# A change to a kernel

A Trainium2 kernel in Tile for eight cores. Each change is traced through the code before it is run; then its result is given, and at the end why.

## The inputs

From the reference program:

~~~python
D_MODEL = 1024
BATCH = 1
SEQ = 1024
DEPTH = 1
CHUNK = 64
Q_BLOCK = 128
HEAD_DIM_RWKV = 64
RWKV_DIM = D_MODEL // 2
RWKV_HEADS = RWKV_DIM // HEAD_DIM_RWKV
DECAY_LORA = 64
ICLR_LORA = 64
GATE_LORA = 160
GN_EPS = 64e-5
MLA_HEADS = D_MODEL // 128
Q_LORA = 384
KV_LORA = 256
QK_NOPE = 64
QK_ROPE = 32
V_HEAD = 64
QK_HEAD = QK_NOPE + QK_ROPE
ROPE_THETA = 10000.0
D_FF = 2752
LN_EPS = 1e-5
RMS_EPS = 1e-6
ALPHA = (2.0 * DEPTH) ** 0.25
BETA = (8.0 * DEPTH) ** -0.25
SHIFT_COLS = 3 * RWKV_DIM + DECAY_LORA + ICLR_LORA + GATE_LORA
MLA_COLS = Q_LORA + KV_LORA + QK_ROPE
IN_COLS = SHIFT_COLS + MLA_COLS + 2 * D_MODEL
kernel_name = "hybrid_rwkv7_mla_macaron_deepnorm"
_first_inputs = setup_float32
~~~

The reference program's inputs, by name, type and shape, before any split over the cores:

~~~text
x: bfloat16 [1, 1024, 1024]
ffn1_w1: bfloat16 [1, 1024, 2752]
ffn1_w3: bfloat16 [1, 1024, 2752]
ffn1_w2: bfloat16 [1, 2752, 1024]
ln1_g: bfloat16 [1, 1024]
ln1_b: bfloat16 [1, 1024]
w_in: bfloat16 [1, 1024, 4544]
mu_shift: bfloat16 [1, 1824]
w0: bfloat16 [1, 512]
w_decay_up: bfloat16 [1, 64, 512]
a0: bfloat16 [1, 512]
w_iclr_up: bfloat16 [1, 64, 512]
w_gate_up: bfloat16 [1, 160, 512]
k_k: bfloat16 [1, 512]
k_a: bfloat16 [1, 512]
r_k: bfloat16 [1, 8, 64]
gn_g: bfloat16 [1, 512]
gn_b: bfloat16 [1, 512]
q_norm_g: bfloat16 [1, 384]
w_q_up: bfloat16 [1, 384, 768]
kv_norm_g: bfloat16 [1, 256]
w_kv_up: bfloat16 [1, 256, 1024]
w_up_rwkv: bfloat16 [1, 512, 1024]
w_up_mla: bfloat16 [1, 512, 1024]
w_o: bfloat16 [1, 1024, 1024]
ln2_g: bfloat16 [1, 1024]
ln2_b: bfloat16 [1, 1024]
ffn2_w1: bfloat16 [1, 1024, 2752]
ffn2_w3: bfloat16 [1, 1024, 2752]
ffn2_w2: bfloat16 [1, 2752, 1024]
ln3_g: bfloat16 [1, 1024]
ln3_b: bfloat16 [1, 1024]
~~~

## The kernel

This version passes the check below. Parts that the changes do not touch are left out, as marked.

~~~python
import numpy as np
import ml_dtypes
import concourse.bass as bass
from concourse import mybir
from concourse.replica_groups import get_hbm_peer
from concourse.libnrt import PhysicalAddress, logical_to_physical_core_id, get_dma_mask_from_physical
BF = mybir.dt.bfloat16
F32 = mybir.dt.float32
AF = mybir.ActivationFunctionType
OP = mybir.AluOpType
AX = mybir.AxisListType
POOL = mybir.EngineType.Pool
G8 = [list(range(8))]
D = 1024
FF = 2752
FH = FF // 2
ALPHA = 2.0 ** 0.25
SHIFT = 1824
MLA0 = 1824
# ... lines 20 to 26 stand in the diff
        "ffn1_w1": (None, None, "hbm"),
# ... lines 28 to 30 left out
def _consts():
# ... lines 32 to 36 left out
    def put(name, a):
        a = np.asarray(a, np.float32)
        cols[name] = (sum(p.shape[1] for p in parts), a.shape[1])
        parts.append(a)
    put("bones", (i // 64 == j // 64))
    put("cen", np.eye(n) - (i // 64 == j // 64) / 64.0)
    su, iu = (i < j), (i <= j)
    put("maskcb", np.concatenate([su, iu], 1))
# ... lines 45 to 51 stand in the diff
    mr = np.zeros((n, 64))
    mr[0, :] = -1e30
    put("amaskr", mr)
# ... lines 55 to 65 left out
def kernel(tc, ins, outs):
    nc = tc.nc
    V, S, T, P = nc.vector, nc.scalar, nc.tensor, nc.gpsimd
# ... lines 69 to 74 left out
    I = {k: (ins[k][0] if ins[k].shape[0] == 1 else ins[k]) for k in ins}
    with (
# ... lines 77 to 83 stand in the diff
        def load(t, o, src, nk, ncol):
            v = t[:, o:o + nk * ncol].rearrange("p (k f) -> p k f", k=nk)
            nc.sync.dma_start(out=v, in_=src)
            return v
# ... lines 88 to 94 stand in the diff
        xp = sb.tile([128, D], BF, name="xp", tag="q1")
        ident_t = sb.tile([128, 128], BF, name="ident_t")
        nc.sync.dma_start(out=xo[:], in_=I["x"][bass.ds(par_ * 128, 128), :])
        S.dma_start(out=ident_t[:], in_=id_d[:, :])
        nc.sync.dma_start(out=xp[:], in_=I["x"][bass.ds(128 - par_ * 128, 128), :])
        ident = ident_t[:]
# ... lines 101 to 112 left out
        def C(name):
            a, w = ccol[name]
            return cst[:, a:a + w]
# ... lines 116 to 121 left out
        prm_rows = {}
        for n in ("k_k", "k_a", "r_k", "gn_g", "gn_b", "q_norm_g", "kv_norm_g"):
            src = I[n]
            if n == "r_k":
                src = src.rearrange("h n -> (h n)")
            rows = src.shape[0] // 128
# ... lines 128 to 134 stand in the diff
        nc.sync.dma_start(out=ctab[:], in_=core_d[bass.ds(pid, 1), :, :].rearrange("o p f -> (o p) f"))
# ... lines 136 to 142 left out
        lnp = {}
        def load_ln(n):
            for s in ("g", "b"):
                t = sb.tile([128, D], BF, name="lnp_" + s)
                nc.sync.dma_start(out=t[:], in_=I["%s_%s" % (n, s)].partition_broadcast(128))
                lnp[n + s] = t
        load_ln("ln1")
        win = I["w_in"].rearrange("(k p) f -> p k f", p=128)
        wA = chunk(win[:, :, MLA0:MLA0 + 512], 8, 512)
        s2 = slot()
        wB = load(s2, 0, win[:, :, MLA0 + 512:MLA0 + 672], 8, 160)
        wqu = load(s2, 1280, I["w_q_up"].rearrange("(k p) f -> p k f", p=128), 3, 768)
# ... lines 155 to 166 left out
        wkvu = load(s3, 0, I["w_kv_up"].rearrange("(k p) f -> p k f", p=128), 2, D)
# ... lines 168 to 170 left out
        def rsqrt(out, in_, w, eps):
            t = wk.tile([128, 8], F32, name="rs_t")
            V.tensor_scalar(t[:, 0:w], in_, 1.0, eps, OP.mult, OP.add)
            P.tensor_tensor(out, t[:, 0:w], nh1[:].to_broadcast([128, w]), OP.pow)
        epsg = sb.tile([128, 1], F32, name="epsg")
        P.memset(epsg[:], 64e-5)
        c8l2 = sb.tile([128, 1], F32, name="c8l2")
# ... lines 178 to 202 stand in the diff
        hT = sb.tile([128, 11, 256], BF, name="ffn1_hT", tag="t7")
        j0 = 0
        for a, b, nco in f1:
            for c0 in range(0, nco, 256):
                nw = min(256, nco - c0)
                pa, pb = psum(), psum()
                for w, pt in ((a, pa), (b, pb)):
                    for j in range((nw + 127) // 128):
                        m = min(128, nw - j * 128)
                        for k in range(8):
# ... lines 213 to 237 stand in the diff
                cc.remote_dma(prx[:], pbf[:], remote_sem=cc.sems[0], pid=peer.peer_pid,
                              routing_id=peer.peer_routing_id, dma_engine_mask=peer.peer_dma_mask)
            cc.wait_inc(cc.sems[0], 16, acquire=[prx[:]])
        prm = sb.tile([128, 64], F32, name="prm")
# ... lines 242 to 247 left out
        omu = sb.tile([128, 15], F32, name="omu")
# ... lines 249 to 252 left out
        V.tensor_scalar(der[:, 4:8], prm[:, ka0:ka0 + 4], -0.5, 1.0, OP.mult, OP.add)
        rmask = sb.tile([128, 4, 128], BF, name="rmask")
        P.memset(rmask[:], 1.0)
# ... lines 256 to 283 stand in the diff
        halo = sb.tile([128, 8], BF, name="halo")
        V.tensor_copy(halo[:], hT1[:, :, 128])
        halos = sb.tile([128, 8, 8], BF, name="halos")
        with tc.collective(replica_groups=G8, shared_outs=[halos[:]], sems=1, stream="halo") as cc:
            (recv,) = cc.sems
            cc.remote_dma_broadcast_einops(halos[:], halo[:], remote_sem=recv, repeat="R p f -> S p R f")
            cc.wait_inc(recv, 16, acquire=[halos[:]])
        hsel = sb.tile([128, 8, 8], F32, name="hsel")
        V.tensor_tensor(hsel[:], halos[:], ctab[:, 32:40].unsqueeze(2).to_broadcast([128, 8, 8]), OP.mult)
# ... lines 293 to 320 stand in the diff
        def shift(dst, src, m, mrow):
            t = wk.tile([128, 128], F32, name="sh_t", bufs=4)
# ... lines 323 to 344 stand in the diff
        V.tensor_tensor(kkr[:], kf[:], bc("k_k"), OP.mult)
        S.activation(flat(ksq), flat(kkr), AF.Square)
        lo = sb.tile([128, 3, 128], F32, name="lo")
        pc = psum()
# ... lines 349 to 354 stand in the diff
        V.tensor_scalar(flat(rn), pn[:], 1e-24, None, OP.max)
        S.activation(flat(rn), flat(rn), AF.Ln, scale=65536.0)
        S.activation(flat(rn), flat(rn), AF.Exp, scale=-0.5, bias=c8l2[:])
# ... lines 358 to 382 left out
        V.tensor_tensor_scan(flat(Lc), flat(rmask), flat(lw), 0.0, OP.mult, OP.add)
        eL = sb.tile([128, 4, 129], F32, name="eL")
        P.memset(eL[:, :, 0:1], 1.0)
# ... lines 386 to 393 stand in the diff
        V.tensor_tensor(flat(fk), flat(fk), flat(kf), OP.mult)
        CR = sb.tile([128, 4, 2, 2, 128], BF, name="CR")
        P.memset(CR[0:64, :, 1], 0.0)
# ... lines 397 to 400 left out
        for par in range(2):
            ps_ = slice(par * 64, par * 64 + 64)
            V.tensor_tensor(CR[ps_, :, par, 0, :], kk[ps_], eL[ps_, :, 0:128], OP.mult)
# ... lines 404 to 410 stand in the diff
            for j in range(4):
                p = psum()
# ... lines 413 to 425 stand in the diff
        for g in range(2):
            level(0, g)
# ... lines 428 to 434 stand in the diff
                T.transpose(p[:, i * 128:(i + 1) * 128], Dt[g][:, i, :], ident)
            S.copy(flat(Dm[g]), p[:, 0:512])
        tok = {}
        def token_major(n, src):
            ptt = psum(BF, 1024)
            for j in range(4):
                T.transpose(ptt[:, j * 128:(j + 1) * 128], src[:, j, :], ident)
            t = sb.tile([128, 512], BF, name="tok_" + n)
# ... lines 443 to 449 stand in the diff
                h = 4 * g + i
                j, par = h // 2, h % 2
                T.matmul(p[:, i * 128:i * 128 + 64], lhsT=CR[:, j, par, 0, :], rhs=ident[:, par * 64:par * 64 + 64],
# ... lines 453 to 455 left out
            S.activation(X[:, 4 * g:4 * g + 4].rearrange("p h f -> p (h f)"), p[:], AF.Copy, scale=-1.0)
# ... lines 457 to 469 stand in the diff
                T.matmul(pt[:], lhsT=ident, rhs=flat(Dt[g]), start=True, stop=False)
                for i in range(4):
                    T.matmul(pt[:, i * 128:(i + 1) * 128], lhsT=Z[g][:, i, :], rhs=Dt[g][:, i, :], start=False, stop=(i == 3))
                if l < 5:
                    nm = wk.tile([128, 4, 128], BF, name="Dm%d" % g)
                    pd = psum()
                    T.matmul(pd[:], lhsT=ident, rhs=flat(Dm[g]), start=True, stop=False)
# ... lines 477 to 485 stand in the diff
        W = sb.tile([128, 8, 128], BF, name="W")
# ... lines 487 to 493 stand in the diff
        for g in range(2):
# ... lines 495 to 501 stand in the diff
            for i in range(4):
# ... lines 503 to 505 left out
            (S.copy if g == 0 else V.tensor_copy)(W[:, 4 * g:4 * g + 4].rearrange("p h f -> p (h f)"), pw2[:])
        bT, kT, dP = ft("bT", BF), ft("kT", BF), ft("dP", BF)
# ... lines 508 to 515 stand in the diff
        P.memset(msg[:], 0.0)
# ... lines 517 to 528 left out
        for par in range(2):
# ... lines 530 to 616 stand in the diff
            mx = wk.tile([128, 8], F32, name="mx", bufs=4)
# ... lines 618 to 624 stand in the diff
                    T.matmul(ps_s[:, w - 64:w], lhsT=C("amaskl")[0:96, :], rhs=C("amaskr")[0:96, :], start=False,
# ... lines 626 to 629 left out
                pss.append((ps_s, c0, w))
            if len(pss) == 2:
# ... lines 632 to 654 stand in the diff
            cc.wait_inc(recv, 16, acquire=[orc[:]])
        pg = psum()
        for j in range(4):
# ... lines 658 to 664 stand in the diff
        rk2 = ft("rk2", BF)
# ... lines 666 to 672 stand in the diff
        P.tensor_tensor(gT[:], gT[:], bc("gn_g"), OP.mult)
        RB = ft("RB", BF)
# ... lines 675 to 679 left out
        pRv = pR[:].rearrange("p (j t) -> p j t", j=4)
# ... lines 681 to 708 stand in the diff
                    T.matmul(p[:, i * 128:(i + 1) * 128], lhsT=wum[:, k, d:d + 128], rhs=oT[:, k, :],
# ... lines 710 to 731 left out
        S.activation(flat(yr), flat(yr), AF.Exp, scale=-0.5)
# ... lines 733 to 736 left out
        for g in range(2):
            p = psum()
            for i in range(4):
                d = (4 * g + i) * 128
                for k in range(4):
# ... lines 742 to 751 stand in the diff
                         start=(k == 0), stop=(k == 7))
        u2 = sb.tile([128, D], F32, name="u")
        for c in range(2):
# ... lines 755 to 771 stand in the diff
# ... lines 772 to 784 left out
        for c in range(6):
            a, b, nco = f2[c]
            pa, pb = psum(), psum()
            for w, pt in ((a, pa), (b, pb)):
                for j in range((nco + 127) // 128):
                    m = min(128, nco - j * 128)
# ... lines 791 to 803 stand in the diff
                T.matmul(po[h][:], lhsT=hT[0:m, j, :], rhs=w2c[j // 4][0:m, j % 4, h * 512:(h + 1) * 512],
                         start=(j == 0), stop=(j == 21))
        u3 = sb.tile([128, D], F32, name="u")
# ... lines 807 to 820 stand in the diff
# ... lines 821 to 823 left out
                cc.remote_dma(evv[rank // 4][:, rank % 4, :], ot[:], remote_sem=cc.sems[0], pid=pa0.pnc,
                              routing_id=pa0.rid, dma_engine_mask=get_dma_mask_from_physical(arm.pa.phys, p0))
                if rank == 0:
# ... lines 827 to 835 stand in the diff
~~~

## The check

Each version is built for the chip and then run in the instruction-level simulator with its race detector on. The run must end, and the outputs must be finite and agree with the reference within bounds. A version can fail by a data race, a semaphore race, a deadlock, NaN or inf, wrong values, a read of memory that it has not written, or a refusal by the build. The simulator fills memory that was never written with NaN and refuses most reads of bytes that still belong to an earlier tile. Tile gives a tile its slot at its first write; tiles of one tag take their slots in the order in which the code first writes them, while other ready work may be reordered; a deadlock over slots is found when the kernel is built.

## Change 1, to the kernel above

~~~diff
--- before.py
+++ after.py
@@ -20,7 +20,7 @@
 GATE0 = 2496
 EM05 = float(np.exp(-0.5))
 SCALE = 96.0 ** -0.5
-WBUFS = 5
+WBUFS = 9
 def input_shard_spec():
     return {
         "x": (None, ("core_a", "core_b"), None),
@@ -45,7 +45,7 @@
     for l in range(7):
         b = 1 << l
         m = (i // (2 * b) == j // (2 * b)) & ((i // b) % 2 == 0) & ((j // b) % 2 == 1)
-        put("lv%d" % l, -1.0 * m)
+        put("lv%d" % l, -1.0 * (m if l in (0, 6) else m.T))
     ml = np.zeros((n, n))
     ml[0, :64] = 1.0
     put("amaskl", ml)
@@ -77,7 +77,7 @@
         tc.sbuf_pool(name="sb", bufs=1) as sb,
         tc.sbuf_pool(name="wp", bufs=WBUFS) as wp,
         tc.sbuf_pool(name="wk", bufs=2) as wk,
-        tc.psum_pool(name="ps", bufs=8) as pp,
+        tc.psum_pool(name="ps", bufs=4) as pp,
     ):
         def slot():
             return wp.tile([128, 4096], BF, name="wchunk", tag="w")
@@ -88,7 +88,9 @@
         def chunk(src, nk, ncol):
             return load(slot(), 0, src, nk, ncol)
         def psum(dt=F32, n=512):
-            return pp.tile([128, n], dt, name="psA", tag="a", bufs=8)
+            return pp.tile([128, n], dt, name="psA", tag="a", bufs=4)
+        def psm(dt=F32, n=512):
+            return pp.tile([128, n], dt, name="psM", tag="m", bufs=4)
         def flat(t):
             return t[:].rearrange("p j t -> p (j t)")
         xo = sb.tile([128, D], BF, name="xo", tag="q0")
@@ -128,7 +130,7 @@
             nc.sync.dma_start(out=prow[r0:r0 + rows, :], in_=src.rearrange("(r f) -> r f", f=128))
             prm_rows[n] = (r0, rows)
             r0 += rows
-        brow = sb.tile([1, 2, 512], BF, name="brow")
+        brow = sb.tile([1, 2, 512], BF, name="brow", tag="r2")
         nc.sync.dma_start(out=brow[:, 0, :], in_=I["w0"].rearrange("(r f) -> r f", r=1))
         nc.sync.dma_start(out=brow[:, 1, :], in_=I["a0"].rearrange("(r f) -> r f", r=1))
         ctab = sb.tile([128, 40], F32, name="ctab")
@@ -178,25 +180,28 @@
         P.memset(c8l2[:], 8.0 * float(np.log(2.0)))
         nh1 = sb.tile([128, 1], F32, name="nh1")
         P.memset(nh1[:], -0.5)
-        def ln_stats(u, eps):
+        def layer_norm(u, n, eps, out, tail=None):
             st = wk.tile([128, 2, 6], F32, name="ln_st")
             for c in range(2):
                 V.bn_stats(st[:, c, :], u[:, c * 512:(c + 1) * 512])
             ag = wk.tile([128, 2], F32, name="ln_ag")
             V.bn_aggr(ag[:], st[:].rearrange("p a b -> p (a b)"))
-            rs = wk.tile([128, 2], F32, name="ln_rs")
-            rsqrt(rs[:, 0:1], ag[:, 1:2], 1, eps)
-            V.scalar_tensor_tensor(rs[:, 1:2], ag[:, 0:1], -1.0, rs[:, 0:1], OP.mult, OP.mult)
-            return rs
-        def ln_apply(u, rs, n, out, c):
-            sl = slice(c * 256, (c + 1) * 256)
-            E = P if c == 3 else V
-            S.activation(u[:, sl], u[:, sl], AF.Identity, bias=rs[:, 1:2], scale=rs[:, 0:1])
-            E.tensor_tensor(u[:, sl], u[:, sl], lnp[n + "g"][:, sl], OP.mult)
-            E.tensor_tensor(out[:, sl], u[:, sl], lnp[n + "b"][:, sl], OP.add)
+            rs = wk.tile([128, 1], F32, name="ln_rs")
+            rsqrt(rs[:], ag[:, 1:2], 1, eps)
+            sls = [slice(c * 256, (c + 1) * 256) for c in range(4)]
+            for c in (0, 3, 1, 2):
+                V.scalar_tensor_tensor(u[:, sls[c]], u[:, sls[c]], ag[:, 0:1], lnp[n + "g"][:, sls[c]], OP.subtract, OP.mult)
+            for c in (0, 3, 1, 2):
+                if c == 3:
+                    S.activation(u[:, sls[c]], u[:, sls[c]], AF.Identity, scale=rs[:])
+                    P.tensor_tensor(out[:, sls[c]], u[:, sls[c]], lnp[n + "b"][:, sls[c]], OP.add)
+                else:
+                    V.scalar_tensor_tensor(out[:, sls[c]], u[:, sls[c]], rs[:], lnp[n + "b"][:, sls[c]], OP.mult, OP.add)
+                if tail:
+                    tail(c, sls[c])
         xT = sb.tile([128, 8, 256], BF, name="xT", tag="t4")
         for i, src in enumerate((xo, xp)):
-            pt = psum(BF, 1024)
+            pt = psm(BF, 1024)
             for k in range(8):
                 T.transpose(pt[:, k * 128:(k + 1) * 128], src[:, k * 128:(k + 1) * 128], ident)
             (V.tensor_copy if i == 0 else S.copy)(xT[:, :, i * 128:(i + 1) * 128], pt[:].rearrange("p (k t) -> p k t", k=8))
@@ -213,25 +218,25 @@
                             T.matmul(pt[0:m, j * 256:(j + 1) * 256], lhsT=w[:, k, c0 + j * 128:c0 + j * 128 + m],
                                      rhs=xT[:, k, :], start=(k == 0), stop=(k == 7))
                 m, n = min(128, nw), (nw + 127) // 128
-                si = wk.tile([128, 512], F32, name="ffn_si", tag="si", bufs=2)
+                si = wk.tile([128, 512], F32, name="ffn_si", tag="si", bufs=3)
                 S.activation(si[0:m, 0:n * 256], pa[0:m, 0:n * 256], AF.Silu)
                 V.tensor_tensor(hT[0:m, j0:j0 + n, :].rearrange("p j t -> p (j t)"), si[0:m, 0:n * 256],
                                 pb[0:m, 0:n * 256], OP.mult)
                 j0 += n
-        def ffn1_out(t0):
-            po = [psum(), psum()]
+        def ffn1_out(t0, last=True):
+            po = [psm(), psm()]
             for j in range(11):
                 m = 96 if j == 10 else 128
                 for h in range(2):
                     T.matmul(po[h][:], lhsT=hT[0:m, j, t0:t0 + 128], rhs=w2c[j // 4][0:m, j % 4, h * 512:(h + 1) * 512],
-                             start=(j == 0), stop=(j == 10))
+                             start=(j == 0), stop=(last and j == 10))
             return po
         pq = ffn1_out(128)
         pbf = sb.tile([128, D], BF, name="pbf", tag="q2")
         S.copy(pbf[:, 0:512], pq[0][:])
         V.tensor_copy(pbf[:, 512:1024], pq[1][:])
         prx = sb.tile([128, D], BF, name="prx", tag="q3")
-        po = ffn1_out(0)
+        po = ffn1_out(0, last=False)
         with tc.collective(replica_groups=G8, shared_outs=[prx[:]], sems=1, stream="pair") as cc:
             for arm in tc.SwitchCoreId([POOL], n=128):
                 peer = get_hbm_peer(arm.pa)
@@ -256,28 +261,30 @@
         P.memset(rmask[:, :, 0:1], 0.0)
         for q in range(1, 4):
             P.memset(wgu[q * 32:q * 32 + 32, 1, :], 0.0)
+        for h in range(2):
+            T.matmul(po[h][:], lhsT=ident, rhs=prx[:, h * 512:(h + 1) * 512], start=False, stop=True)
         u = sb.tile([128, D], F32, name="u")
         for c in range(2):
             sl = slice(c * 512, (c + 1) * 512)
-            V.scalar_tensor_tensor(u[:, sl], prx[:, sl], 0.5 / ALPHA, xo[:, sl], OP.mult, OP.add)
-        for c in range(2):
-            sl = slice(c * 512, (c + 1) * 512)
-            V.scalar_tensor_tensor(u[:, sl], po[c][:], 0.5 / ALPHA, u[:, sl], OP.mult, OP.add)
+            V.scalar_tensor_tensor(u[:, sl], po[c][:], 0.5 / ALPHA, xo[:, sl], OP.mult, OP.add)
         h1 = sb.tile([128, D], F32, name="h1")
         h1b = sb.tile([128, D], BF, name="h1b")
         h1l = sb.tile([128, D], BF, name="h1l", tag="m0")
         hT1 = sb.tile([128, 8, 129], BF, name="hT1")
         lT1 = sb.tile([128, 8, 128], BF, name="lT1", tag="m1")
-        rs = ln_stats(u, 1e-5 / ALPHA ** 2)
-        pth, ptl = psum(BF, 1024), psum(BF, 1024)
-        for c in (3, 0, 1, 2):
+        def tail(c, sl):
+            S.copy(h1b[:, sl], h1[:, sl])
+        layer_norm(u, "ln1", 1e-5 / ALPHA ** 2, h1, tail)
+        for c in (0, 3, 1, 2):
             sl = slice(c * 256, (c + 1) * 256)
-            ln_apply(u, rs, "ln1", h1, c)
-            S.copy(h1b[:, sl], h1[:, sl])
             (P if c == 3 else V).tensor_tensor(h1l[:, sl], h1[:, sl], h1b[:, sl], OP.subtract)
-        for c in range(8):
-            T.transpose(pth[:, c * 128:(c + 1) * 128], h1b[:, c * 128:(c + 1) * 128], ident)
-        V.tensor_copy(hT1[:, :, 1:129], pth[:].rearrange("p (k t) -> p k t", k=8))
+        pth = [psm(BF, 512), psm(BF, 512)]
+        ptl = psum(BF, 1024)
+        for c in (0, 1, 6, 7, 2, 3, 4, 5):
+            o = (c % 4) * 128
+            T.transpose(pth[c // 4][:, o:o + 128], h1b[:, c * 128:(c + 1) * 128], ident)
+        V.tensor_copy(hT1[:, 0:4, 1:129], pth[0][:].rearrange("p (k t) -> p k t", k=4))
+        S.copy(hT1[:, 4:8, 1:129], pth[1][:].rearrange("p (k t) -> p k t", k=4))
         for c in range(8):
             T.transpose(ptl[:, c * 128:(c + 1) * 128], h1l[:, c * 128:(c + 1) * 128], ident)
         S.copy(flat(lT1), ptl[:])
@@ -293,28 +300,17 @@
         hs1 = sb.tile([128, 8], F32, name="hs1")
         V.tensor_reduce(hs1[:], hsel[:].rearrange("p r k -> p k r"), AX.X, OP.add)
         V.tensor_copy(hT1[:, :, 0], hs1[:])
-        latf = sb.tile([128, 5, 128], BF, name="lath")
-        latl = sb.tile([128, 5, 128], BF, name="latl")
-        lsq = sb.tile([128, 5, 128], BF, name="lsq")
-        pl = [psum() for _ in range(5)]
-        for s, src in enumerate((hT1[:, :, 1:129], lT1[:])):
+        latf = sb.tile([128, 5, 128], BF, name="lath", tag="g0")
+        latl = sb.tile([128, 5, 128], BF, name="latl", tag="g1")
+        lsq = sb.tile([128, 5, 128], BF, name="lsq", tag="g2")
+        pl = [psm() for _ in range(4)] + [psum()]
+        def lat_pass(s, src):
             for j in range(5):
                 w, c = (wA, j * 128) if j < 4 else (wB, 0)
                 for k in range(8):
                     T.matmul(pl[j][:, 0:128], lhsT=w[:, k, c:c + 128], rhs=src[:, k, :],
                              start=(s == 0 and k == 0), stop=(s == 1 and k == 7))
-        pk = psum()
-        for s, src in enumerate((hT1[:, :, 1:129], lT1[:])):
-            for k in range(8):
-                T.matmul(pk[:, 0:32], lhsT=src[:, k, :], rhs=wB[:, k, 128:160],
-                         start=(s == 0 and k == 0), stop=(s == 1 and k == 7))
-        ng0 = prm_rows["q_norm_g"][0]
-        for j in range(5):
-            sl = pl[j][:, 0:128]
-            g = prm[:, ng0 + j:ng0 + j + 1]
-            S.activation(latf[:, j, :], sl, AF.Identity, scale=g)
-            V.scalar_tensor_tensor(latl[:, j, :], sl, g, latf[:, j, :], OP.mult, OP.subtract)
-            S.activation(lsq[:, j, :], sl, AF.Square)
+        lat_pass(0, hT1[:, :, 1:129])
         def proj(w, c0, m, dst):
             for k in range(8):
                 T.matmul(dst, lhsT=w[:, k, c0:c0 + m], rhs=hT1[:, k, :], start=(k == 0), stop=(k == 7))
@@ -323,22 +319,31 @@
             S.activation(t[0:m, :], src[:, 1:129], AF.Identity, scale=omu[0:m, mrow:mrow + 1])
             V.scalar_tensor_tensor(dst, src[:, 0:128], prm[0:m, mrow:mrow + 1], t[0:m, :], OP.mult, OP.add)
         def ft(name, dt=F32):
-            if name in ("gT", "bg", "RB"):
+            if name in ("gT", "bg", "RB", "eN"):
                 return sb.tile([128, 4, 128], dt, name=name)
             if dt is BF:
-                return sb.tile([128, 4, 128], dt, name="b_" + name, tag="b1", bufs=12)
-            return sb.tile([128, 4, 128], dt, name="f_" + name, tag="f2", bufs=7)
+                return sb.tile([128, 4, 128], dt, name="b_" + name, tag="b1", bufs=10)
+            return sb.tile([128, 4, 128], dt, name="f_" + name, tag="f2", bufs=5)
         def bc(name):
             r, n = prm_rows[name]
             return prm[:, r:r + n].unsqueeze(2).to_broadcast([128, n, 128])
-        def proj4(n, row):
+        def proj4(n, row, slow=False):
             t = ft("p_" + n, BF)
+            if slow:
+                t1, t2 = ft("t1"), ft("t2")
             for jj in range(2):
                 pr = psum()
                 for j in range(2):
                     proj(wrkv[n], (2 * jj + j) * 128, 128, pr[:, j * 129:(j + 1) * 129])
                 for j in range(2):
-                    shift(t[:, 2 * jj + j, :], pr[:, j * 129:(j + 1) * 129], 128, row + 2 * jj + j)
+                    i, src = 2 * jj + j, pr[:, j * 129:(j + 1) * 129]
+                    if slow:
+                        S.activation(t1[:, i, :], src[:, 1:129], AF.Identity, scale=omu[:, row + i:row + i + 1])
+                        S.activation(t2[:, i, :], src[:, 0:128], AF.Identity, scale=prm[:, row + i:row + i + 1])
+                    else:
+                        shift(t[:, i, :], src, 128, row + i)
+            if slow:
+                P.tensor_tensor(flat(t), flat(t1), flat(t2), OP.add)
             return t
         kf = proj4("k", 4)
         kkr, ksq = ft("kkr"), ft("ksq", BF)
@@ -349,6 +354,12 @@
         proj(wC, 0, 128, pc[:, 0:129])
         proj(wC, 128, 128, pc[:, 129:258])
         proj(wC, 256, 32, pc[0:32, 258:387])
+        lat_pass(1, lT1[:])
+        pk = psum()
+        for s, src in enumerate((hT1[:, :, 1:129], lT1[:])):
+            for k in range(8):
+                T.matmul(pk[:, 0:32], lhsT=src[:, k, :], rhs=wB[:, k, 128:160],
+                         start=(s == 0 and k == 0), stop=(s == 1 and k == 7))
         pn = psum()
         T.matmul(pn[:], lhsT=C("bones"), rhs=flat(ksq), start=True, stop=True)
         rn = ft("rn")
@@ -386,8 +397,8 @@
         S.activation(eL[:, :, 1:129], Lc[:], AF.Exp, scale=-0.5 * EM05)
         eN = ft("eN")
         S.activation(eN[:], Lc[:], AF.Exp, scale=0.5 * EM05)
-        rf = proj4("r", 0)
-        vf = proj4("v", 8)
+        rf = proj4("r", 0, True)
+        vf = proj4("v", 8, True)
         fk = ft("fk", BF)
         for j in range(4):
             S.activation(fk[:, j, :], ta[:, j, :], AF.Identity, scale=der[:, j:j + 1], bias=der[:, 4 + j:5 + j])
@@ -404,7 +415,7 @@
             P.tensor_tensor(CR[ps_, :, par, 1, :], rf[ps_], eL[ps_, :, 1:129], OP.mult)
         V.scalar_tensor_tensor(flat(bh), flat(ab), 0.5, flat(eN), OP.mult, OP.mult)
         V.tensor_tensor(flat(kh), flat(fk), flat(eN), OP.mult)
-        AT = sb.tile([128, 8, 2, 128], BF, name="AT")
+        AT = sb.tile([128, 8, 2, 128], BF, name="AT", tag="u")
         AK = sb.tile([128, 8, 2, 128], BF, name="AK", tag="t4")
         mk = C("maskcb").unsqueeze(1).to_broadcast([128, 2, 256])
         for dst, lh in ((AT, bh), (AK, kh)):
@@ -413,13 +424,92 @@
                 for par in range(2):
                     T.matmul(p[:, par * 256:(par + 1) * 256], lhsT=lh[:, j, :],
                              rhs=CR[:, j, par].rearrange("p c t -> p (c t)"), start=True, stop=True)
-                V.tensor_tensor(dst[:, 2 * j:2 * j + 2].rearrange("p h c t -> p h (c t)"),
-                                p[:].rearrange("p (h c) -> p h c", h=2), mk, OP.mult)
+                dv = dst[:, 2 * j:2 * j + 2].rearrange("p h c t -> p h (c t)")
+                if dst is AT:
+                    V.tensor_tensor(dv, p[:].rearrange("p (h c) -> p h c", h=2), mk, OP.mult)
+                else:
+                    S.copy(dv, p[:].rearrange("p (h c) -> p h c", h=2))
+                    P.tensor_tensor(dv, dv, mk, OP.mult)
+        ng0 = prm_rows["q_norm_g"][0]
+        for j in range(5):
+            sl = pl[j][:, 0:128]
+            g = prm[:, ng0 + j:ng0 + j + 1]
+            S.activation(latf[:, j, :], sl, AF.Identity, scale=g)
+            V.scalar_tensor_tensor(latl[:, j, :], sl, g, latf[:, j, :], OP.mult, OP.subtract)
+            S.activation(lsq[:, j, :], sl, AF.Square)
+        for j in range(3):
+            T.matmul(pk[:, 64:65], lhsT=lsq[:, j, :], rhs=C("ones")[:, 0:1], start=(j == 0), stop=(j == 2))
+        for j in range(2):
+            T.matmul(pk[:, 65:66], lhsT=lsq[:, 3 + j, :], rhs=C("ones")[:, 0:1], start=(j == 0), stop=(j == 1))
+        rms = sb.tile([128, 2], F32, name="rms")
+        rst = sb.tile([128, 2], F32, name="rst")
+        V.tensor_scalar(rms[:, 0:1], pk[:, 64:65], 1.0 / 384, 1e-6, OP.mult, OP.add)
+        V.tensor_scalar(rms[:, 1:2], pk[:, 65:66], 1.0 / 256, 1e-6, OP.mult, OP.add)
+        P.tensor_tensor(rst[:], rms[:], nh1[:].to_broadcast([128, 2]), OP.pow)
+        snd = sb.tile([128, 8, 448], BF, name="snd", tag="t7")
+        qpe = sb.tile([128, 9, 32], F32, name="qpe", tag="g3")
+        V.tensor_copy(qpe[:, 8, :], pk[:, 0:32])
+        for g in range(2):
+            hs = slice(4 * g, 4 * g + 4)
+            pqh = psm()
+            for s, src in enumerate((latf, latl)):
+                for j in range(3):
+                    T.matmul(pqh[:, 0:384], lhsT=src[:, j, :], rhs=wqu[:, j, 384 * g:384 * g + 384],
+                             start=(s == 0 and j == 0), stop=(s == 1 and j == 2))
+            pqv = pqh[:, 0:384].rearrange("p (h f) -> p h f", h=4)
+            S.activation(snd[:, hs, 0:64], pqv[:, :, 0:64], AF.Identity, scale=rst[:, 0:1])
+            V.scalar_tensor_tensor(snd[:, hs, 96:160], pqv[:, :, 0:64], rst[:, 0:1], snd[:, hs, 0:64], OP.mult, OP.subtract)
+            S.activation(qpe[:, hs, :], pqv[:, :, 64:96], AF.Identity, scale=rst[:, 0:1])
+        rt = sb.tile([128, 4, 9, 16], F32, name="rt", tag="r3")
+        cosb = ctab[:, 0:16].unsqueeze(1).to_broadcast([128, 9, 16])
+        sinb = ctab[:, 16:32].unsqueeze(1).to_broadcast([128, 9, 16])
+        x1, x2 = qpe[:, :, 0:16], qpe[:, :, 16:32]
+        P.tensor_tensor(rt[:, 0], x1, cosb, OP.mult)
+        P.tensor_tensor(rt[:, 1], x2, sinb, OP.mult)
+        V.tensor_tensor(rt[:, 2], x2, cosb, OP.mult)
+        V.tensor_tensor(rt[:, 3], x1, sinb, OP.mult)
+        rp = sb.tile([128, 9, 32], F32, name="rp")
+        P.tensor_tensor(rp[:, :, 0:16], rt[:, 0], rt[:, 1], OP.subtract)
+        V.tensor_tensor(rp[:, :, 16:32], rt[:, 2], rt[:, 3], OP.add)
+        V.tensor_copy(snd[:, :, 64:96], rp[:, 0:8, :])
+        V.tensor_tensor(snd[:, :, 160:192], rp[:, 0:8, :], snd[:, :, 64:96], OP.subtract)
+        kp = rp[:, 8:9, :].to_broadcast([128, 8, 32])
+        P.tensor_copy(snd[:, :, 256:288], kp)
+        P.tensor_tensor(snd[:, :, 352:384], kp, snd[:, :, 256:288], OP.subtract)
+        for g in range(2):
+            hs = slice(4 * g, 4 * g + 4)
+            pkv = psm()
+            for s, src in enumerate((latf, latl)):
+                for j in range(2):
+                    T.matmul(pkv[:], lhsT=src[:, 3 + j, :], rhs=wkvu[:, j, g * 512:(g + 1) * 512],
+                             start=(s == 0 and j == 0), stop=(s == 1 and j == 1))
+            pkvv = pkv[:].rearrange("p (h f) -> p h f", h=4)
+            S.activation(snd[:, hs, 192:256], pkvv[:, :, 0:64], AF.Identity, scale=rst[:, 1:2])
+            V.scalar_tensor_tensor(snd[:, hs, 288:352], pkvv[:, :, 0:64], rst[:, 1:2], snd[:, hs, 192:256], OP.mult, OP.subtract)
+            S.activation(snd[:, hs, 384:448], pkvv[:, :, 64:128], AF.Identity, scale=rst[:, 1:2])
+        rcv = sb.tile([128, 8, 448], BF, name="rcv")
+        with tc.collective(replica_groups=G8, shared_outs=[rcv[:]], sems=1, stream="qkv") as cc:
+            (recv,) = cc.sems
+            cc.remote_dma_broadcast_einops(rcv[:], snd[:], remote_sem=recv, rearrange="R p S f -> S p R f")
+            cc.wait_inc(recv, 16, acquire=[rcv[:]])
+        tg = sb.tile([128, 16, 128], BF, name="tg")
+        for q in range(4):
+            wG = chunk(win[:, :, GATE0 + 512 * q:GATE0 + 512 * (q + 1)], 8, 512)
+            p = psm()
+            for j in range(4):
+                for k in range(8):
+                    T.matmul(p[:, j * 128:(j + 1) * 128], lhsT=wG[:, k, j * 128:(j + 1) * 128], rhs=hT1[:, k, 1:129],
+                             start=(k == 0), stop=(k == 7))
+            S.activation(tg[:, 4 * q:4 * q + 4, :].rearrange("p j t -> p (j t)"), p[:], AF.Tanh, scale=0.5)
+        wum = chunk(I["w_up_mla"].rearrange("(k p) f -> p k f", p=128), 4, D)
+        wur = chunk(I["w_up_rwkv"].rearrange("(k p) f -> p k f", p=128), 4, D)
+        wo = [chunk(I["w_o"][c * 512:(c + 1) * 512, :].rearrange("(k p) f -> p k f", p=128), 4, D) for c in range(2)]
+        load_ln("ln2")
         lv = {}
         def level(l, g):
-            t = sb.tile([128, 4, 128], BF, name="lv%d_%d" % (l, g), tag="lv%d" % g, bufs=4)
+            t = sb.tile([128, 4, 128], BF, name="lv%d_%d" % (l, g), tag="lv%d" % g, bufs=2)
             mm = C("lv%d" % l).unsqueeze(1).to_broadcast([128, 4, 128])
-            (V if l < 2 else P).tensor_tensor(t[:], AT[:, 4 * g:4 * g + 4, 0, :], mm, OP.mult)
+            (V if l < 1 else P).tensor_tensor(t[:], AT[:, 4 * g:4 * g + 4, 0, :], mm, OP.mult)
             lv[l, g] = t
         Dm, Dt = [None, None], [None, None]
         idb = ident.unsqueeze(1).to_broadcast([128, 4, 128])
@@ -428,7 +518,6 @@
             Dt[g] = wk.tile([128, 4, 128], BF, name="Dt%d" % g)
             V.tensor_tensor(Dt[g][:], lv[0, g][:], idb, OP.add)
         for g in range(2):
-            level(1, g)
             Dm[g] = wk.tile([128, 4, 128], BF, name="Dm%d" % g)
             p = psum(BF, 1024)
             for i in range(4):
@@ -443,7 +532,7 @@
             S.copy(t[:], ptt[:, 0:512])
             tok[n] = t
         token_major("v", vf)
-        X = sb.tile([128, 8, 128], BF, name="X")
+        X = sb.tile([128, 8, 128], BF, name="X", tag="r2")
         def rhs(g):
             p = psum()
             for i in range(4):
@@ -457,13 +546,15 @@
         for l in range(1, 6):
             Z = [None, None]
             for g in range(2):
-                if l < 6:
-                    level(l + 1, g)
+                if l == 2:
+                    level(6, g)
                 pz = psum()
                 for i in range(4):
-                    T.matmul(pz[:, i * 128:(i + 1) * 128], lhsT=lv[l, g][:, i, :], rhs=Dm[g][:, i, :], start=True, stop=True)
-                Z[g] = wk.tile([128, 4, 128], BF, name="Z%d" % g)
-                (S.copy if g == 0 else V.tensor_copy)(flat(Z[g]), pz[:])
+                    T.matmul(pz[:, i * 128:(i + 1) * 128], lhsT=AT[:, 4 * g + i, 0, :], rhs=Dm[g][:, i, :],
+                             start=True, stop=True)
+                Z[g] = wk.tile([128, 4, 128], BF, name="Z%d" % g, bufs=1)
+                V.tensor_tensor(Z[g][:], pz[:].rearrange("p (h t) -> p h t", h=4),
+                                C("lv%d" % l).unsqueeze(1).to_broadcast([128, 4, 128]), OP.mult)
             for g in range(2):
                 nt = wk.tile([128, 4, 128], BF, name="Dt%d" % g)
                 pt = psum()
@@ -477,9 +568,9 @@
                     for i in range(4):
                         T.matmul(pd[:, i * 128:(i + 1) * 128], lhsT=Dt[g][:, i, :], rhs=Z[g][:, i, :], start=False,
                                  stop=(i == 3))
-                    V.tensor_copy(flat(nm), pd[:])
+                    S.copy(flat(nm), pd[:])
                     Dm[g] = nm
-                S.copy(flat(nt), pt[:])
+                (S.copy if g == 0 else V.tensor_copy)(flat(nt), pt[:])
                 Dt[g] = nt
             if l in (2, 3):
                 rhs(l - 2)
@@ -487,7 +578,7 @@
         xs, ys = [None, None], [None, None]
         for g in range(2):
             px = psum()
-            xs[g] = wk.tile([128, 4, 128], BF, name="Z%d" % g)
+            xs[g] = wk.tile([128, 4, 128], BF, name="Z%d" % g, bufs=1)
             for i in range(4):
                 T.matmul(px[:, i * 128:(i + 1) * 128], lhsT=Dt[g][:, i, :], rhs=X[:, 4 * g + i, :], start=True, stop=True)
             (S.copy if g == 0 else V.tensor_copy)(flat(xs[g]), px[:])
@@ -495,7 +586,7 @@
             py = psum()
             for i in range(4):
                 T.matmul(py[:, i * 128:(i + 1) * 128], lhsT=lv[6, g][:, i, :], rhs=xs[g][:, i, :], start=True, stop=True)
-            ys[g] = wk.tile([128, 4, 128], BF, name="Z%d" % g)
+            ys[g] = wk.tile([128, 4, 128], BF, name="Z%d" % g, bufs=1)
             (S.copy if g == 0 else V.tensor_copy)(flat(ys[g]), py[:])
         for g in range(2):
             pw2 = psum()
@@ -508,8 +599,7 @@
         elb = eL[:, :, 128:129].to_broadcast([128, 4, 128])
         P.tensor_tensor(bT[:], bh[:], elb, OP.mult)
         P.tensor_tensor(kT[:], kh[:], elb, OP.mult)
-        for j in range(4):
-            V.tensor_scalar(dP[:, j, :], ident, eL[:, j, 128:129], None, OP.mult)
+        P.tensor_tensor(dP[:], idb, elb, OP.mult)
         token_major("b", bT)
         token_major("k", kT)
         msg = sb.tile([128, 8, 192], BF, name="msg")
@@ -530,87 +620,32 @@
             ps_ = slice(par * 64, par * 64 + 64)
             V.tensor_copy(msgv[ps_, :, par, par * 64:par * 64 + 64], pmv[ps_, :, 0:64])
             S.copy(msgv[ps_, :, par, 128:192], pmv[ps_, :, 64:128])
-        mrc = sb.tile([128, 8, 192], BF, name="mrc")
+        mrc = sb.tile([128, 8, 192], BF, name="mrc", tag="r3")
         with tc.collective(replica_groups=G8, shared_outs=[mrc[:]], sems=1, stream="chunk") as cc:
             (recv,) = cc.sems
             cc.remote_dma_broadcast_einops(mrc[:], msg[:], remote_sem=recv, rearrange="R p S f -> S p R f")
             cc.wait_inc(recv, 16, acquire=[mrc[:]])
-        SS = sb.tile([128, 8, 64], BF, name="SS")
+        SS = sb.tile([128, 8, 64], BF, name="SS", tag="g2")
         P.memset(SS[:, 0, :], 0.0)
         for c in range(7):
             pS = psum()
             T.matmul(pS[:, 0:64], lhsT=ident, rhs=mrc[:, c, 128:192], start=True, stop=False)
             T.matmul(pS[:, 0:64], lhsT=mrc[:, c, 0:128], rhs=SS[:, c, :], start=False, stop=True)
             V.tensor_copy(SS[:, c + 1, :], pS[:, 0:64])
-        src_ = sb.tile([128, 8, 64], BF, name="Src")
+        src_ = sb.tile([128, 8, 64], BF, name="Src", tag="g3")
         with tc.collective(replica_groups=G8, shared_outs=[src_[:]], sems=1, stream="state") as cc:
             (recv,) = cc.sems
             cc.remote_dma_broadcast_einops(src_[:], SS[:], remote_sem=recv, rearrange="R p S f -> S p R f")
             cc.wait_inc(recv, 16, acquire=[src_[:]])
-        for j in range(3):
-            T.matmul(pk[:, 64:65], lhsT=lsq[:, j, :], rhs=C("ones")[:, 0:1], start=(j == 0), stop=(j == 2))
-        for j in range(2):
-            T.matmul(pk[:, 65:66], lhsT=lsq[:, 3 + j, :], rhs=C("ones")[:, 0:1], start=(j == 0), stop=(j == 1))
-        rms = sb.tile([128, 2], F32, name="rms")
-        rst = sb.tile([128, 2], F32, name="rst")
-        V.tensor_scalar(rms[:, 0:1], pk[:, 64:65], 1.0 / 384, 1e-6, OP.mult, OP.add)
-        V.tensor_scalar(rms[:, 1:2], pk[:, 65:66], 1.0 / 256, 1e-6, OP.mult, OP.add)
-        P.tensor_tensor(rst[:], rms[:], nh1[:].to_broadcast([128, 2]), OP.pow)
-        snd = sb.tile([128, 8, 448], BF, name="snd", tag="t7")
-        qpe = sb.tile([128, 9, 32], F32, name="qpe")
-        V.tensor_copy(qpe[:, 8, :], pk[:, 0:32])
-        for g in range(2):
-            hs = slice(4 * g, 4 * g + 4)
-            pqh = psum()
-            for s, src in enumerate((latf, latl)):
-                for j in range(3):
-                    T.matmul(pqh[:, 0:384], lhsT=src[:, j, :], rhs=wqu[:, j, 384 * g:384 * g + 384],
-                             start=(s == 0 and j == 0), stop=(s == 1 and j == 2))
-            pqv = pqh[:, 0:384].rearrange("p (h f) -> p h f", h=4)
-            S.activation(snd[:, hs, 0:64], pqv[:, :, 0:64], AF.Identity, scale=rst[:, 0:1])
-            V.scalar_tensor_tensor(snd[:, hs, 96:160], pqv[:, :, 0:64], rst[:, 0:1], snd[:, hs, 0:64], OP.mult, OP.subtract)
-            S.activation(qpe[:, hs, :], pqv[:, :, 64:96], AF.Identity, scale=rst[:, 0:1])
-        rt = sb.tile([128, 4, 9, 16], F32, name="rt")
-        cosb = ctab[:, 0:16].unsqueeze(1).to_broadcast([128, 9, 16])
-        sinb = ctab[:, 16:32].unsqueeze(1).to_broadcast([128, 9, 16])
-        x1, x2 = qpe[:, :, 0:16], qpe[:, :, 16:32]
-        P.tensor_tensor(rt[:, 0], x1, cosb, OP.mult)
-        P.tensor_tensor(rt[:, 1], x2, sinb, OP.mult)
-        V.tensor_tensor(rt[:, 2], x2, cosb, OP.mult)
-        V.tensor_tensor(rt[:, 3], x1, sinb, OP.mult)
-        rp = sb.tile([128, 9, 32], F32, name="rp")
-        P.tensor_tensor(rp[:, :, 0:16], rt[:, 0], rt[:, 1], OP.subtract)
-        V.tensor_tensor(rp[:, :, 16:32], rt[:, 2], rt[:, 3], OP.add)
-        V.tensor_copy(snd[:, :, 64:96], rp[:, 0:8, :])
-        V.tensor_tensor(snd[:, :, 160:192], rp[:, 0:8, :], snd[:, :, 64:96], OP.subtract)
-        kp = rp[:, 8:9, :].to_broadcast([128, 8, 32])
-        P.tensor_copy(snd[:, :, 256:288], kp)
-        P.tensor_tensor(snd[:, :, 352:384], kp, snd[:, :, 256:288], OP.subtract)
-        for g in range(2):
-            hs = slice(4 * g, 4 * g + 4)
-            pkv = psum()
-            for s, src in enumerate((latf, latl)):
-                for j in range(2):
-                    T.matmul(pkv[:], lhsT=src[:, 3 + j, :], rhs=wkvu[:, j, g * 512:(g + 1) * 512],
-                             start=(s == 0 and j == 0), stop=(s == 1 and j == 1))
-            pkvv = pkv[:].rearrange("p (h f) -> p h f", h=4)
-            S.activation(snd[:, hs, 192:256], pkvv[:, :, 0:64], AF.Identity, scale=rst[:, 1:2])
-            V.scalar_tensor_tensor(snd[:, hs, 288:352], pkvv[:, :, 0:64], rst[:, 1:2], snd[:, hs, 192:256], OP.mult, OP.subtract)
-            S.activation(snd[:, hs, 384:448], pkvv[:, :, 64:128], AF.Identity, scale=rst[:, 1:2])
-        rcv = sb.tile([128, 8, 448], BF, name="rcv")
-        with tc.collective(replica_groups=G8, shared_outs=[rcv[:]], sems=1, stream="qkv") as cc:
-            (recv,) = cc.sems
-            cc.remote_dma_broadcast_einops(rcv[:], snd[:], remote_sem=recv, rearrange="R p S f -> S p R f")
-            cc.wait_inc(recv, 16, acquire=[rcv[:]])
         qk = {}
         for n, o, tg_ in (("qh", 0, "q0"), ("kh", 192, "q1"), ("ql", 96, "q2"), ("kl", 288, "q3")):
             t = sb.tile([96, 8, 128], BF, name="T_" + n, tag=tg_)
-            p = psum(BF, 1024)
+            p = psm(BF, 1024)
             for i in range(8):
                 T.transpose(p[0:96, i * 128:(i + 1) * 128], rcv[:, i, o:o + 96], ident)
             (S.copy if n[0] == "q" else V.tensor_copy)(flat(t), p[0:96, :])
             qk[n] = flat(t)
-        osd = sb.tile([128, 8, 64], BF, name="osd")
+        osd = sb.tile([128, 8, 64], BF, name="osd", tag="g0")
         for i in range(7, -1, -1):
             nk = 128 * (i + 1)
             qs = slice(i * 128, i * 128 + 128)
@@ -618,7 +653,7 @@
             pss = []
             for b, c0 in enumerate(range(0, nk, 512)):
                 c1 = min(nk, c0 + 512)
-                ps_s = psum()
+                ps_s = psm()
                 w = c1 - c0
                 T.matmul(ps_s[:, 0:w], lhsT=qk["qh"][:, qs], rhs=qk["kh"][:, c0:c1], start=True, stop=False)
                 if c1 == nk:
@@ -632,23 +667,23 @@
                 V.tensor_scalar(mx[:, 2:3], mx[:, 0:1], mx[:, 1:2], -SCALE, OP.max, OP.mult)
             else:
                 V.tensor_scalar(mx[:, 2:3], mx[:, 0:1], -SCALE, None, OP.mult)
-            pr_ = wk.tile([128, 1024], BF, name="prob")
+            pr_ = wk.tile([128, 1024], BF, name="prob", tag="si", bufs=3)
             for b, (ps_s, c0, w) in enumerate(pss):
                 S.activation(pr_[:, c0:c0 + w], ps_s[:, 0:w], AF.Exp, bias=mx[:, 2:3], scale=SCALE,
                              accum_out=mx[:, 3 + b:4 + b])
             if len(pss) == 2:
                 V.tensor_tensor(mx[:, 3:4], mx[:, 3:4], mx[:, 4:5], OP.add)
             V.reciprocal(mx[:, 5:6], mx[:, 3:4])
-            ptp = psum(BF, 1024)
+            ptp = psm(BF, 1024)
             for c in range(i + 1):
                 T.transpose(ptp[:, c * 128:(c + 1) * 128], pr_[:, c * 128:(c + 1) * 128], ident)
             pT = wk.tile([128, 8, 128], BF, name="probT")
             (V.tensor_copy if i % 2 else S.copy)(pT[:, 0:i + 1, :].rearrange("p a b -> p (a b)"), ptp[:, 0:nk])
-            po_ = psum()
+            po_ = psm()
             for c in range(i + 1):
                 T.matmul(po_[:, 0:64], lhsT=pT[:, c, :], rhs=rcv[:, c, 384:448], start=(c == 0), stop=(c == i))
             V.tensor_scalar(osd[:, i, :], po_[:, 0:64], mx[:, 5:6], None, OP.mult)
-        orc = sb.tile([128, 8, 64], BF, name="orc")
+        orc = sb.tile([128, 8, 64], BF, name="orc", tag="g1")
         with tc.collective(replica_groups=G8, shared_outs=[orc[:]], sems=1, stream="att") as cc:
             (recv,) = cc.sems
             cc.remote_dma_broadcast_einops(orc[:], osd[:], remote_sem=recv, rearrange="R p S f -> S p R f")
@@ -658,7 +693,7 @@
             js = slice(j * 128, (j + 1) * 128)
             T.matmul(pg[:, js], lhsT=wgu[:, 0, js], rhs=lob[:, 1, :], start=True, stop=False)
             T.matmul(pg[:, js], lhsT=wgu[:, 1, js], rhs=lob[:, 2, :], start=False, stop=True)
-        gT = ft("gT")
+        gT = ft("gT", BF)
         S.copy(flat(gT), pg[:])
         rk = ft("rk", BF)
         P.tensor_tensor(flat(rk), flat(rf), flat(fk), OP.mult)
@@ -666,7 +701,7 @@
         P.tensor_tensor(rk2[:], rk[:], bc("r_k"), OP.mult)
         pb_ = psum()
         T.matmul(pb_[:], lhsT=C("bones"), rhs=flat(rk2), start=True, stop=True)
-        bg = ft("bg")
+        bg = ft("bg", BF)
         V.tensor_tensor(flat(bg), pb_[:], flat(vf), OP.mult)
         P.tensor_tensor(bg[:], bg[:], bc("gn_b"), OP.add)
         P.tensor_tensor(flat(bg), flat(bg), flat(gT), OP.mult)
@@ -681,28 +716,15 @@
         for par in range(2):
             ps_ = slice(par * 64, par * 64 + 64)
             V.tensor_tensor(RB[ps_], pRv[ps_], CR[ps_, :, par, 1, :], OP.add)
-        tg = sb.tile([128, 16, 128], BF, name="tg")
-        for q in range(4):
-            wG = chunk(win[:, :, GATE0 + 512 * q:GATE0 + 512 * (q + 1)], 8, 512)
-            p = psum()
-            for j in range(4):
-                for k in range(8):
-                    T.matmul(p[:, j * 128:(j + 1) * 128], lhsT=wG[:, k, j * 128:(j + 1) * 128], rhs=hT1[:, k, 1:129],
-                             start=(k == 0), stop=(k == 7))
-            S.activation(tg[:, 4 * q:4 * q + 4, :].rearrange("p j t -> p (j t)"), p[:], AF.Tanh, scale=0.5)
-        wum = chunk(I["w_up_mla"].rearrange("(k p) f -> p k f", p=128), 4, D)
-        wur = chunk(I["w_up_rwkv"].rearrange("(k p) f -> p k f", p=128), 4, D)
-        wo = [chunk(I["w_o"][c * 512:(c + 1) * 512, :].rearrange("(k p) f -> p k f", p=128), 4, D) for c in range(2)]
-        load_ln("ln2")
         oT = ft("oT", BF)
-        p = psum(BF, 1024)
+        p = psm(BF, 1024)
         orf = orc[:].rearrange("p h f -> p (h f)")
         for j in range(4):
             T.transpose(p[:, j * 128:(j + 1) * 128], orf[:, j * 128:(j + 1) * 128], ident)
         S.copy(flat(oT), p[:, 0:512])
         mix = sb.tile([128, 8, 128], BF, name="mix", tag="m0")
         for g in range(2):
-            p = psum()
+            p = psm()
             for i in range(4):
                 d = (4 * g + i) * 128
                 for k in range(4):
@@ -742,10 +764,10 @@
                     T.matmul(p[:, i * 128:(i + 1) * 128], lhsT=wur[:, k, d:d + 128], rhs=yz[:, k, :],
                              start=(k == 0), stop=(k == 3))
             sl = slice(g * 512, (g + 1) * 512)
-            t = wk.tile([128, 512], F32, name="mixt", tag="si", bufs=2)
+            t = wk.tile([128, 512], F32, name="mixt", tag="si", bufs=3)
             V.scalar_tensor_tensor(t[:], tg[:, 4 * g:4 * g + 4, :].rearrange("p j t -> p (j t)"), 1.0, p[:], OP.add, OP.mult)
             V.tensor_tensor(flat(mxb)[:, sl], t[:], flat(mix)[:, sl], OP.add)
-        po = [psum(), psum()]
+        po = [psm(), psm()]
         for k in range(8):
             for h in range(2):
                 T.matmul(po[h][:], lhsT=mxb[:, k, :], rhs=wo[k // 4][:, k % 4, h * 512:(h + 1) * 512],
@@ -755,17 +777,17 @@
             sl = slice(c * 512, (c + 1) * 512)
             V.scalar_tensor_tensor(u2[:, sl], po[c][:], 0.5 / ALPHA, h1[:, sl], OP.mult, OP.add)
         h2 = sb.tile([128, D], F32, name="h1")
-        rs = ln_stats(u2, 1e-5 / ALPHA ** 2)
         h2b = sb.tile([128, D], BF, name="h1b")
-        for c in (3, 0, 1, 2):
-            sl = slice(c * 256, (c + 1) * 256)
-            ln_apply(u2, rs, "ln2", h2, c)
+        def tail2(c, sl):
             S.copy(h2b[:, sl], h2[:, sl])
+        layer_norm(u2, "ln2", 1e-5 / ALPHA ** 2, h2, tail2)
         hT2 = sb.tile([128, 8, 128], BF, name="hT2", tag="m0")
-        pt = psum(BF, 1024)
-        for c in range(8):
-            T.transpose(pt[:, c * 128:(c + 1) * 128], h2b[:, c * 128:(c + 1) * 128], ident)
-        V.tensor_copy(flat(hT2), pt[:])
+        pth = [psum(BF, 512), psum(BF, 512)]
+        for c in (0, 1, 6, 7, 2, 3, 4, 5):
+            o = (c % 4) * 128
+            T.transpose(pth[c // 4][:, o:o + 128], h2b[:, c * 128:(c + 1) * 128], ident)
+        V.tensor_copy(hT2[:, 0:4, :].rearrange("p k t -> p (k t)"), pth[0][:])
+        S.copy(hT2[:, 4:8, :].rearrange("p k t -> p (k t)"), pth[1][:])
         w1 = I["ffn2_w1"].rearrange("(k p) f -> p k f", p=128)
         w3 = I["ffn2_w3"].rearrange("(k p) f -> p k f", p=128)
         f2 = []
@@ -791,13 +813,13 @@
                     for k in range(8):
                         T.matmul(pt[0:m, j * 128:(j + 1) * 128], lhsT=w[:, k, j * 128:j * 128 + m],
                                  rhs=hT2[:, k, :], start=(k == 0), stop=(k == 7))
-            si = wk.tile([128, 512], F32, name="ffn_si", tag="si", bufs=2)
+            si = wk.tile([128, 512], F32, name="ffn_si", tag="si", bufs=3)
             for m, j0, j1 in ([(128, 0, 4)] if nco == 512 else [(128, 0, 1), (64, 1, 2)]):
                 sl = slice(j0 * 128, j1 * 128)
                 S.activation(si[0:m, sl], pa[0:m, sl], AF.Silu)
                 V.tensor_tensor(hT[0:m, c * 4 + j0:c * 4 + j1, :].rearrange("p j t -> p (j t)"),
                                 si[0:m, sl], pb[0:m, sl], OP.mult)
-        po = [psum(), psum()]
+        po = [psm(), psm()]
         for j in range(22):
             m = 64 if j == 21 else 128
             for h in range(2):
@@ -807,14 +829,10 @@
         for c in range(2):
             sl = slice(c * 512, (c + 1) * 512)
             V.scalar_tensor_tensor(u3[:, sl], po[c][:], 0.5 / ALPHA, h2[:, sl], OP.mult, OP.add)
-        rs = ln_stats(u3, 1e-5 / ALPHA ** 2)
         ot = sb.tile([128, D], BF, name="h1b")
-        for c in (3, 0, 1, 2):
-            ln_apply(u3, rs, "ln3", ot, c)
+        layer_norm(u3, "ln3", 1e-5 / ALPHA ** 2, ot)
         ev = [slot(), slot()]
         evv = [t[:].rearrange("p (r f) -> p r f", r=4) for t in ev]
-        for t in ev:
-            P.memset(t[:], 0.0)
         with tc.collective(replica_groups=G8, shared_outs=evv, sems=1, stream="out") as cc:
             for arm in tc.SwitchCoreId([POOL], n=512):
                 rank = arm.logical % 8
@@ -827,9 +845,6 @@
                     tot = sum(get_dma_mask_from_physical(logical_to_physical_core_id(base + r, node), p0).bit_count()
                               for r in range(8))
                     cc.wait_inc(cc.sems[0], tot, acquire=evv)
-        sent = V.memset(ot[:, 0:1], 0.0)
-        ov = outs[0][0].rearrange("(r p) f -> p r f", p=128)
-        for q in range(2):
-            st = nc.sync.dma_start(out=ov[:, 4 * q:4 * q + 4, :], in_=evv[q])
-            tc.add_manual_dep(st.ins, sent.ins.name, mybir.DependencyInfo(mybir.DependencyClass.Sync, mybir.DependencyReason.DATA),
-                              reason="store after the send")
+                    ov = outs[0][0].rearrange("(r p) f -> p r f", p=128)
+                    for q in range(2):
+                        P.dma_start(out=ov[:, 4 * q:4 * q + 4, :], in_=evv[q])
~~~

### Trace

1. Hunks in diff order.
- `WBUFS` 5 to 9; `lv1`..`lv5` masks transposed.
- PSUM split into tag `a` (4) and `m` (4).
- `brow` joins tag `r2`; `layer_norm` replaces `ln_stats`/`ln_apply`.
- `si` gets 3 buffers; `po` stays open for an identity matmul on `prx`.
- `h1b` transposes go to two half banks; latents get tags `g0`..`g2`, with `pl` in 4 `m` banks plus one `a` bank.
- `eN` gets its own slot; `b1` 12 to 10, `f2` 7 to 5; `proj4` gains a slow path.
- `AT` takes tag `u`; AK is masked on GpSimd; the MLA block and gate projections move earlier.
- `lv` 2 buffers, `Z` 1 buffer, and Z is masked after its matmul.
- `dP` in one op; `mrc`, `SS`, `src_`, `osd`, `orc`, `prob` share tags; `gT`, `bg` become BF16.
- The zeroing of `ev` goes, and rank 0 alone stores.

2. Mask algebra. Old Z is `(AT*mask).T @ Dm`; new is `(AT.T @ Dm)` times `C("lv%d")`. At l=1, `Dm` is block diagonal with blocks of 2. Block (odd, even) of `AT.T @ Dm` is AT.T's block times one diagonal block, so masking afterwards gives the same block, provided the mask is transposed. `m if l in (0, 6) else m.T` does that for 1..5. Middle l=3 has blocks of 8, last l=5 blocks of 32; same argument. Levels 0 and 6 remain masks on AT and keep `m`. `level(6, g)` is called at l=2, before `lv[6, g]` is read. Equal values.

3. `Z%d` with `bufs=1`. Does any trip need two of them? In the loop, Z[g] is read by the `pt` and `pd` matmuls, and the next trip's Z is written only after its `pz`, which needs the new `Dm`. The end is tighter: `xs[g]` then `ys[g]` share the one slot. The printed reader of `xs` is the `py` matmul, and the `ys` copy needs `py` finished, so the release precedes the write. If `pw2` also read `xs`, the slot would never free before `ys`. Its operands are left out. The algebra permits `Dt.T @ X + Dt.T @ ys`, which does not need `xs`; nothing printed shows a late `xs` read. It remains a risk, not a finding.

4. PSUM count: 4+4 tiles, one bank each, 8 banks. `pq` takes two `m` banks, `po` two. `pth` takes the `pq` banks after the `pbf` copies. `pl[0..3]` need all four: `po` is released by `u`, `pth` by the `hT1` copies. Between `lat_pass(0)` and the `ng0` loop no printed line calls `psm()`. Tag `a` holds `pl[4]` and `pk`, leaving two for `pr`, `pc`, `pn` and the AT/AK tiles, each consumed shortly. The attention trip i=7 uses two `ps_s`, `ptp`, `po_`: four. i=6 takes two freed by `Exp`; i=0 uses three in all. No printed circular wait.

5. Accumulation bits. The Trainium skill's PSUM page says `first_mm` clears bits of a whole bank on the written quadrants. Does interrupted accumulation lose a partial? `po` waits for `prx` in its own bank, as does each `pl` between passes; interleaved matmuls write other live tiles. In `pk`, columns 64 and 65 start after group 0:32 is complete, and clearing leaves data. The `prx` sum is scaled once by `0.5 / ALPHA`, as before.

6. `layer_norm`: `(u - mean) * g`, then times `rs` plus `b`, equals the old formula. For c=3 ScalarE scales and GpSimd adds, all SBUF. Each `tail` copies a slice after it is written, and transpose order 0,1,6,7 matches slices 0 and 3.

7. GpSimd operands: AK goes PSUM to SBUF by `S.copy`, then `P.tensor_tensor(dv, dv, mk)` in SBUF. The slow projection reads `pr` on ScalarE only and adds SBUF `t1`, `t2` on GpSimd. `dP` reads `ident` and `eL`. None touches PSUM.

8. Shared tags: `u` then `AT` then `u2`: AT's last readers are l=5 matmuls, well before `u2`. `brow` then `X`, `latf` then `osd`, `latl` then `orc`, `lsq` then `SS`, `qpe` then `src_`, `rt` then `mrc`: every earlier tile is finished in code order. `rt`, `latl` and `qpe` precede remotely written tiles; each is listed in `shared_outs`, whose ready signals hold the senders. For `f2`, `ta` plus two pairs `t1`,`t2` fit five if `ta` is there. For `b1` around `bT`, the live set `rf`, `vf`, `fk`, `bh`, `kh`, `bT`, `kT`, `dP` is eight.

9. Weights: `wG` x4, `wum`, `wur`, two `wo` are eight new slots of nine. A long holder such as `wgu`, if it sits in a weight slot, makes nine; older weights release through projections that need none of the new loads.

10. Space: weights add 32 KiB. Printed savings are about 26 KiB (`u`/AT 4, `lv` 4, `b1` 2, `f2` less `eN` 2, Z 2, `prob` 2, `gT`/`bg` 2, `rt` 2.25, `r2` 2, `g` tags 4). Net is near +6 KiB; the total cannot be formed from the printed lines.

11. Output tail. Removed: the memset, `sent` and the manual dependence. Who writes `evv` before the store? On rank 0 eight senders fill `evv[rank // 4][:, rank % 4, :]`, rank 0 giving [0][0], rank 3 [0][3], rank 7 [1][3]: all rows. `cc.wait_inc(cc.sems[0], tot, acquire=evv)` precedes the `P.dma_start` lines in the same arm. Other ranks no longer read `evv`, so their unwritten bytes are harmless. Their `outs` stay unwritten; formerly they were zeros, which could not have matched the reference, so those copies appear not to be compared. No output spec is printed.

12. Weighing: no printed line yields a certain fault. The candidates are the unseen `pw2` operands, the unseen space total and unwritten outputs on ranks 1 to 7. The riskiest new access is the store of an unzeroed `evv`, closed by the `tot` wait. The forecast is a pass.

Verdict before the run: it passes the check (chance of passing: 69 in 100).

### Result

The version passed the check.

## Why change 1 passed

A near version read memory that it had not written, or went out of bounds:

~~~text
concourse.bass_interp.WorkerFailure: Worker process crashed during simulation: 7 (exit code 1), 8 (exit code 1)
Worker 7 raised RuntimeError: Attempt to read data for sbuf tensor wchunk_2718 (id: 254) accessed memory that's potentially conflicting with
- wchunk_2242 (line 83, id: 230)
(The other workers' errors are in this exception's `raised`, and on stderr.)
~~~

From that version to this one:

~~~diff
--- before.py
+++ after.py
@@ -846,8 +846,5 @@
                               for r in range(8))
                     cc.wait_inc(cc.sems[0], tot, acquire=evv)
-        sent = V.memset(ot[:, 0:1], 0.0)
-        ov = outs[0][0].rearrange("(r p) f -> p r f", p=128)
-        for q in range(2):
-            st = nc.sync.dma_start(out=ov[:, 4 * q:4 * q + 4, :], in_=evv[q])
-            tc.add_manual_dep(st.ins, sent.ins.name, mybir.DependencyInfo(mybir.DependencyClass.Sync, mybir.DependencyReason.DATA),
-                              reason="store after the send")
+                    ov = outs[0][0].rearrange("(r p) f -> p r f", p=128)
+                    for q in range(2):
+                        P.dma_start(out=ov[:, 4 * q:4 * q + 4, :], in_=evv[q])
~~~

The place most likely to break is the output store, because the change drops `P.memset(t[:], 0.0)` for both `ev` tiles. From then on only the core in the `rank == 0` arm has valid bytes there: all eight senders fill `evv[rank // 4][:, rank % 4, :]`, which covers both tiles completely.

The store now stands under `if rank == 0`, after `cc.wait_inc(cc.sems[0], tot, acquire=evv)`. By default that line halts no engine; it makes this core's later accesses to `evv` wait for the count `tot`. The two `P.dma_start` lines are such accesses, so they run after every row has arrived, and the other cores never read `evv`.

The near version also lacked the memset but kept `nc.sync.dma_start(out=ov[:, 4 * q:4 * q + 4, :], in_=evv[q])` after the join, on every core. Its manual dependence on `sent` gave an order and no bytes. Worker 7 then read `wchunk_2718`, whose slot still held bytes of `wchunk_2242`, and the simulator refused; worker 7 is likely a core other than rank 0. The rule comes from the message and the check: for most reads, the bytes of a tile must be written before they are read. In the passing kernel before the change, the memset protected the same stores.

On a chip. No chip run of this version is shown, and a pass in the simulator leaves that open.

The trace in hindsight. Step 11 decided it: it asked who writes `evv` before the store, counted all eight rows and saw that "Other ranks no longer read `evv`". Its words "precedes the `P.dma_start` lines" are true, but the order comes from `acquire=evv`, which makes the later accesses to `evv` wait, not from the wait's place in the arm alone. Step 3 rested on the left-out `pw2` operands, step 10 on a total it could not form, step 9 on unseen weight holders, and step 8 on an unseen `ta`. Step 8 also calls the l=5 matmuls the last readers of `AT`, which the printed lines do not show: they never read the half `AT[:, :, 1, :]`, so any reader of it stands in left-out lines. The pass settles these for the simulator, along with the doubt about unwritten `outs` on ranks 1 to 7.

To carry over. When a change removes the zeroing of a buffer that other cores fill, check that every remaining read of it stands only on the core that receives the data and falls under the `acquire=` of its count.
